# A change to a kernel

A Trainium2 kernel in raw Bass. Each change is traced through the code before it is run; then its result is given, and at the end why.

## The inputs

From the reference program:

~~~python
D_MODEL = 1024
BATCH = 1
SEQ = 256
DEPTH = 2
DEC_BATCH = 8
DEC_SEQ = 4
PAST_LEN = 2048
PAGE_SIZE = 128
N_MIXERS = 2
N_A_LAYERS = (DEPTH + 1) // 2
N_B_LAYERS = DEPTH // 2
S5_GROUP = 16
S5_GROUPS = D_MODEL // S5_GROUP
S5_STATE = 64
S5_DT_MIN = 1e-3
S5_DT_MAX = 1e-1
HG_EXPAND = 128
HG_HEADS = D_MODEL // HG_EXPAND
HG_DK = HG_EXPAND
HG_FDIM = HG_HEADS * HG_DK
HG_DV = D_MODEL // HG_HEADS
HG_CHUNK = 64
PEER_HEADS = 8
PEER_NKEYS = 128
PEER_EXPERTS = PEER_NKEYS * PEER_NKEYS
PEER_TOPK = 16
PEER_DKEY = 256
PEER_HALF = PEER_DKEY // 2
PEER_BLOCK = 256
RMS_EPS = 1e-6
kernel_name = "hybrid_s5_hgrn2_peer_step"
F32 = jnp.float32
~~~

The reference program's inputs, by name, type and shape:

~~~text
x_prompt: float32 [1, 256, 1024]
x_sample: float32 [8, 4, 1024]
state_s5_re: float32 [1, 8, 64, 64]
state_s5_im: float32 [1, 8, 64, 64]
state_hgrn: float32 [1, 8, 8, 128, 128]
norm_mix: float32 [2, 1024]
norm_ffn: float32 [2, 1024]
norm_final: float32 [1024]
s5_lambda_re: float32 [1, 64, 64]
s5_lambda_im: float32 [1, 64, 64]
s5_log_dt: float32 [1, 64]
s5_b_re: float32 [1, 64, 64, 16]
s5_b_im: float32 [1, 64, 64, 16]
s5_c_re: float32 [1, 64, 16, 64]
s5_c_im: float32 [1, 64, 16, 64]
s5_d: float32 [1, 1024]
s5_w_glu: float32 [1, 1024, 2048]
hg_w_in: float32 [1, 1024, 4096]
hg_lower_bounds: float32 [2, 1024]
hg_norm_w: float32 [1, 128]
hg_w_out: float32 [1, 1024, 1024]
peer_w_q: float32 [2, 1024, 2048]
peer_keys1: float32 [2, 128, 128]
peer_keys2: float32 [2, 128, 128]
peer_u: float32 [2, 16384, 1024]
peer_v: float32 [2, 16384, 1024]
~~~

## The kernel

This version passes the check below. Parts that the changes do not touch are left out, as marked.

~~~python
from contextlib import ExitStack
import numpy as np
import concourse.bass as bass
from concourse import mybir
F32 = mybir.dt.float32
F16 = mybir.dt.float16
I32 = mybir.dt.int32
U32 = mybir.dt.uint32
ACT = mybir.ActivationFunctionType
ALU = mybir.AluOpType
AX = mybir.AxisListType
ds = bass.ds
P = 128
D = 1024
KC = D // P
TP, NB, LS = 256, 8, 4
TS = NB * LS
T = TP + TS
# ... lines 19 to 21 left out
QC = 4
HH = 8
CH = 64
NCH = TP // CH
PH, NK, TK = 8, 128, 16
# ... lines 27 to 33 left out
LOWEST = -3.0e38
# ... lines 35 to 39 left out
FIRST, _n = {}, 0
for _name, _c in SEGMENTS:
    FIRST[_name] = _n
# ... lines 43 to 49 left out
ACC = [[(c, 0, 0, T)] for c in range(6)] + \
      [[(0, T, 0, 512 - T), (1, T, 512 - T, 2 * T - 512)], [(2, T, 0, 512 - T), (3, T, 512 - T, 2 * T - 512)]]
class Count:
    def __init__(self, eng, sem):
        self.eng, self.sem, self.n, self.loop = eng, sem, 0, None
    def add(self, ins):
        ins.then_inc(self.sem, 1)
        self.n += 1
        return self.n
    def wait(self, n=None):
        v = self.n if n is None else n
        self.eng.wait_ge(self.sem, v if self.loop is None else v + self.loop)
# ... lines 62 to 69 left out
def build(nc, t_in, t_out):
    with ExitStack() as ctx:
        def sb(name, shape, dt=F32):
            return ctx.enter_context(nc.sbuf_tensor(name, shape, dt))
        def sem(name):
            return ctx.enter_context(nc.semaphore(name))
        big = sb("big", [P, NK * T])
        xT = sb("xT", [P, KC, T])
        hT = sb("hT", [P, KC, T])
# ... lines 79 to 83 left out
        ones = sb("ones", [P, P])
        iota_r = sb("iota_r", [P, NK, GT], F16)
        iota_c = sb("iota_c", [P, NC_])
        epsc = sb("epsc", [P, 1])
        normw = sb("normw", [P, 5, KC])
        std = sb("std", [P, T])
# ... lines 90 to 103 left out
        small = sb("small", [P, 256])
        ps = ctx.enter_context(nc.psum_tensor("ps", [P, 8, 512], F32))
        def bg(off, n):
            return big[:, off:off + n]
# ... lines 108 to 113 left out
        hs_hi = sem("hs_hi")
        hs_lo = sem("hs_lo")
        s_const = sem("s_const")
# ... lines 117 to 123 stand in the diff
        dv = sem("dv")
        x_ready = sem("x_ready")
        norm_sq = sem("norm_sq")
        norm_ss = sem("norm_ss")
        norm_std = sem("norm_std")
        norm_h = sem("norm_h")
# ... lines 130 to 132 left out
        def lo_done(eng, name, i, k):
            lo_half_done(eng, name, i, k, 1)
        def lo_half_done(eng, name, i, k, h):
            eng.wait_ge(lo_pool if name in BY_POOL else lo_dve, i * 2 * RING + (2 * (LO_FIRST[name] + k) + h + 1))
        def block_used(eng, name, i, k):
            eng.wait_ge(used, i * 2 * RING + 2 * (FIRST[name] + k + 1))
        def stream_segment(sp, name, before):
            src, trips = t_in[name], N_BLOCKS[name] // RING
            def load(i, k):
                sp.dma_start(ring[:, k, :], src[i * RING + k]).then_inc(loaded[k], 16)
# ... lines 143 to 151 left out
        def split_hi(act, name, i, k):
            i, k = (i, k) if k < RING else (i + 1, k - RING)
            n0 = FIRST[name]
            act.wait_ge(loaded[k], i * 16 + 16 * (n0 // RING + 1))
            scale = SC
            if name in BY_POOL:
                nc.scalar.activation(ring[:, k, :], ring[:, k, :], ACT.Copy, scale=SC).then_inc(scaled, 1)
                act.wait_ge(scaled, i * RING + (LO_FIRST[name] + k + 1))
                scale = 1.0
            for h in range(2):
                if not (n0 == 0 and isinstance(i, int) and i == 0 and k < 2):
                    act.wait_ge(used, i * 2 * RING + (2 * (n0 + k) - 3 + h))
                cols = slice(h * HALF, (h + 1) * HALF)
                nc.scalar.activation(wsp[:, k % 2, 0, cols], ring[:, k, cols], ACT.Copy,
                                     scale=scale).then_inc(hi_ready, 1)
        def split_lo(eng, name, i, k):
            i, k = (i, k) if k < RING else (i + 1, k - RING)
            for h in range(2):
                eng.wait_ge(hi_ready, i * 2 * RING + (2 * (FIRST[name] + k) + h + 1))
                cols = slice(h * HALF, (h + 1) * HALF)
                hi, lo, w = wsp[:, k % 2, 0, cols], wsp[:, k % 2, 1, cols], ring[:, k, cols]
                if name in BY_POOL:
                    nc.gpsimd.tensor_tensor(lo, w, hi, ALU.subtract).then_inc(lo_pool, 1)
                else:
                    nc.vector.scalar_tensor_tensor(out=lo, in0=w, scalar=SC, in1=hi, op0=ALU.mult,
                                                   op1=ALU.subtract).then_inc(lo_dve, 1)
        def split_pool(g, name):
# ... lines 179 to 200 stand in the diff
                body(trips - 1, False, True)
        def three_passes(out, slot, c, hi, lo, start, stop, **kw):
            w_hi, w_lo = (wsp[:, slot, f, c * P:(c + 1) * P] for f in range(2))
# ... lines 204 to 213 stand in the diff
                    if c % 4 == 3:
                        mm.then_inc(used, 1)
                if after:
                    after(i, k, first)
            per_block(pe, name, None, post, a, b)
        def high_part(c):
            return nc.scalar.activation(hs[:, 0, c, :], hT[:, c, :], ACT.Copy, scale=SC)
# ... lines 221 to 259 stand in the diff
        TAB = [bg(TMPW + 4096 * k, 4096).rearrange("p (q t) -> p q t", q=PAIRS) for k in range(4)]
        bbar = bg(34816, 1024).rearrange("p (r n) -> p r n", r=2)
        craw = bg(35840, 1024).rearrange("p (r n) -> p r n", r=2)
# ... lines 263 to 267 left out
        def s5_take(n):
            nonlocal w0
            w0 += n
            return bg(w0 - n, n)
# ... lines 272 to 458 left out
        def table_done(eng):
            eng.wait_ge(s5_tab_add, tab_add_before(8))
            eng.wait_ge(s5_tab_addv, 16)
        def fill_diag(dst, src, c, done, scale=1.0):
            for g2 in range(2):
# ... lines 464 to 466 left out
                nc.scalar.activation(d, s, ACT.Copy, scale=scale).then_inc(done, 1)
# ... lines 468 to 474 left out
        def s5_pairs_pool(g):
# ... lines 476 to 490 left out
            def body(i, first, last):
                for k in range(8):
                    add_in(i, k, first)
                    if k:
                        mul_out(i, k - 1, first)
                    elif not first:
                        mul_out(i - 1, 7, False)
            s5_trips(g, body)
            mul_out(3, 7, False)
        def s5_pairs_pe(pe):
            def transposes(i, x, first, r):
# ... lines 502 to 504 left out
                for q in range(QC):
                    mm = nc.tensor.transpose(ps[:, r, q * P:(q + 1) * P], bdiag[x][:, r, q * P:(q + 1) * P],
                                             ident[:, :])
                if r:
                    mm.then_inc(s5_tr, 1)
            def c_products(i, k, first):
# ... lines 511 to 517 left out
                for m, (r, (a, b)) in enumerate(((0, (0, 0)), (1, (0, 1)), (2, (1, 1)), (1, (1, 0)))):
                    mm = nc.tensor.matmul(ps[:, 6 + x, 0:TP], cdiag[x][:, r, q * P:(q + 1) * P],
                                          pout[k % 4][a][:, b, :], start=(q == 0 and m == 0),
                                          stop=(q == QC - 1 and m == 3))
                mm.then_inc(s5_cs, 1)
            for r in range(2):
                transposes(0, 0, True, r)
            pe.wait_ge(norm_h, KC)
            def body(i, first, last):
                for k in range(8):
                    x = k // QC
                    if k % QC == 0:
                        pe.wait_ge(s5_trc, i * 4 + 2 * x + 2)
                    if not (first and k < 2):
                        pe.wait_ge(s5_min, i * 16 + 2 * (k - 2) + 2)
                        pe.wait_ge(s5_smp, i * 8 + k - 1)
                    for r in range(2):
                        mm = nc.tensor.matmul(ps[:, 2 + 2 * (k % 2) + r, 0:T], btr[x][:, r, (k % QC) * P:(k % QC + 1) * P],
                                              hT[:, ds(i * 2 + x, 1), :].rearrange("p o t -> p (o t)"),
                                              start=True, stop=True)
                    mm.then_inc(s5_bu, 1)
                    if k >= 3:
                        c_products(i, k - 3, first)
                    elif not first:
                        c_products(i - 1, 5 + k, False)
                    if k in (1, 2):
                        transposes(i, 1, first, k - 1)
                    elif k in (5, 6) and not last:
                        transposes(i + 1, 0, False, k - 5)
# ... lines 547 to 550 left out
        def s5_pairs_act(act):
# ... lines 552 to 557 left out
            def copy_b(i, x, first):
# ... lines 559 to 561 left out
                for r in range(2):
                    nc.scalar.activation(btr[x][:, r, :], ps[:, r, :], ACT.Copy).then_inc(s5_trc, 1)
            def end_of(i, k):
                act.wait_ge(s5_scan, i * 16 + 2 * k + 2)
                nc.scalar.activation(zend[:, :, ds(i * 8 + k, 1)], zsc[k % 2][:, :, TP - 1:TP],
                                     ACT.Copy).then_inc(s5_end, 1)
# ... lines 568 to 571 left out
            def body(i, first, last):
                for k in range(8):
                    x, q = k // QC, k % QC
                    act.wait_ge(s5_bu, i * 8 + k + 1)
                    nc.scalar.activation(
                        ST[:, :, ds(i * 8 + k, 1), TP:T].rearrange("p r o t -> p r (o t)"),
                        ps[:, 2 + 2 * (k % 2):4 + 2 * (k % 2), TP:T], ACT.Copy).then_inc(s5_smp, 1)
                    if k >= 2:
                        end_of(i, k - 2)
                    elif not first:
                        end_of(i - 1, 6 + k)
                    nxt = (i, 1, first) if x == 0 else (i + 1, 0, False)
                    if q == 0 and not (x and last):
                        fill_b(*nxt)
                    elif q == 1:
                        if not first:
                            act.wait_ge(s5_cs, i * 8 + 4 * x - 4)
                        elif x == 0:
                            act.wait_ge(s5_zc, 2)
                        fill_diag(cdiag[x][:, 0:2, :], craw, i * 2 + x, s5_dc)
                        fill_diag(cdiag[x][:, 2:3, :], craw[:, 0:1, :], i * 2 + x, s5_dc, scale=-1.0)
                    elif q == 3 and not (x and last):
                        copy_b(*nxt)
# ... lines 595 to 597 left out
        def s5_pairs_dve(v, cnt):
# ... lines 599 to 627 left out
            def body(i, first, last):
                for k in range(8):
                    mul_in(i, k, first)
                    if k:
                        scan_out(i, k - 1, first)
                    elif not first:
                        scan_out(i - 1, 7, False)
                    if k % QC == 0 and not first:
                        y_prompt(i - 1, k // QC)
                    if last and k % 2:
                        s5_sample_step(v, cnt, 0, k // 2)
# ... lines 639 to 641 left out
        def s5_sample_step(v, cnt, half, s):
# ... lines 643 to 645 left out
            if s == 0:
                v.wait_ge(s5_smp, HQ * half + HQ)
                v.wait_ge(s5_s0, 16)
            else:
                v.wait_ge(s5_rec, 8 * half + 2 * s)
# ... lines 651 to 660 left out
        def s5_samples_dve(v, cnt):
            tt = nc.vector.tensor_tensor
# ... lines 663 to 668 stand in the diff
                in1=ps[:, 7, 0:TP], op0=ALU.mult, op1=ALU.add).then_inc(s5_yp, 1)
            s5_out_dve(v)
# ... lines 671 to 679 left out
        def s5_out_pe(pe):
            def body(i, first):
                for x in range(2):
                    pe.wait_ge(s5_dc, 4 * KC + i * 4 + 2 * x + 2)
                    if first:
                        pe.wait_ge(s5_min, 2 * PAIRS)
                        pe.wait_ge(s5_smp, PAIRS)
                    else:
                        pe.wait_ge(s5_yd, i * 2 + x - 1)
                    for q in range(QC):
                        for r in range(2):
                            mm = nc.tensor.matmul(ps[:, 2 + x, 0:TS], cdiag[x][:, r, q * P:(q + 1) * P],
                                                  ST[:, r, ds(i * 8 + x * QC + q, 1), TP:T].rearrange("p o t -> p (o t)"),
                                                  start=(q == 0 and r == 0), stop=(q == QC - 1 and r == 1))
                    mm.then_inc(s5_y, 1)
# ... lines 695 to 700 left out
        def s5_out_dve(v):
            with v.Fori(0, 4) as i:
                for x in range(2):
                    v.wait_ge(s5_y, i * 2 + x + 1)
                    u = hT[:, ds(i * 2 + x, 1), TP:T].rearrange("p o t -> p (o t)")
                    nc.vector.scalar_tensor_tensor(out=u, in0=u, scalar=dcol[:, ds(i * 2 + x, 1)],
                                                   in1=ps[:, 2 + x, 0:TS], op0=ALU.mult, op1=ALU.add).then_inc(s5_yd, 1)
        def s5_out_act(act):
            def gelu(c):
                act.wait_ge(s5_yp, c + 1)
                act.wait_ge(s5_yd, c + 1)
                u = hT[:, ds(c, 1), :].rearrange("p o t -> p (o t)")
                nc.scalar.activation(u, u, ACT.Gelu).then_inc(s5_g, 1)
            def body(i, first):
                for x in range(2):
                    if first:
                        act.wait_ge(s5_cs, 28 + 4 * x)
                    else:
                        act.wait_ge(s5_y, i * 2 + x - 1)
# ... lines 720 to 725 stand in the diff
            gelu(KC - 1)
            for c in range(KC):
                act.wait_ge(s5_g, c + 1)
                high_part(c).then_inc(hs_hi, 1)
        sig = [bg(TMPW + T * k, T) for k in range(2)]
        gated = [bg(TMPW + 2 * T + T * k, T) for k in range(2)]
        glu_sig = sem("glu_sig")
# ... lines 733 to 744 stand in the diff
                if k % 2:
                    m = k // 2
                    block_used(act, "glu", i, k)
# ... lines 748 to 754 stand in the diff
                low_part(c).then_inc(hs_lo, 1)
            def post(i, k, first):
                if k % 2:
                    m = k // 2
                    v.wait_ge(glu_sig, i * 2 + m + 1)
                    if not first:
                        v.wait_ge(glu_x, i * 2 + m - 1)
                    nc.vector.scalar_tensor_tensor(out=gated[m], in0=zbank(k - 1), scalar=UNSC, in1=sig[m],
                                                   op0=ALU.mult, op1=ALU.mult).then_inc(glu_mul, 1)
# ... lines 764 to 770 stand in the diff
        UT = (UB - UA) // RING
        o = UB * T
        def take(n, dt=None):
            nonlocal o
            a = bg(o, n)
# ... lines 776 to 796 left out
        pq = [sem(f"peer_q{L}") for L in range(2)]
# ... lines 798 to 810 left out
        pmul = [sem(f"peer_mul{L}") for L in range(2)]
        pacc = [sem(f"peer_acc{L}") for L in range(2)]
# ... lines 813 to 819 stand in the diff
                pe.wait_ge(pq[L], i * 4 + k + 1)
                if not (first and k < 2):
                    pe.wait_ge(ptk[L], i * 4 + k - 1)
                for j, (t0, w) in enumerate(TILES):
                    mm = nc.tensor.matmul(ps[0:w, k % 2, j * NK:(j + 1) * NK], qbuf[k % 2][:, t0:t0 + w],
                                          keysT[:, L, k % 2, :], start=True, stop=True)
                mm.then_inc(psc[L], 1)
            def after(i, k, first):
                if k:
# ... lines 829 to 845 stand in the diff
        def peer_topk_dve(v, cnt, L):
            vv = nc.vector
            states_out(v, L)
            for b in range(2 * PH):
# ... lines 850 to 858 left out
                for j, (_, w) in enumerate(TILES):
                    s = ps[0:w, b % 2, j * NK:(j + 1) * NK]
                    ins = vv.match_replace(rest[j][0:w, :], val[0:w, j, f, h, 0:8], s, LOWEST)
                    if j == 2:
                        ins.then_inc(ptk[L], 1)
# ... lines 864 to 911 left out
        def peer_gates_dve(v, cnt, L):
# ... lines 913 to 920 left out
            for j, (t0, w) in enumerate(TILES):
# ... lines 922 to 927 left out
                for m, (dst, sign) in enumerate(((neg_i1T, -1.0), (i2T, 1.0))):
                    vv.tensor_scalar(dst[:, t0:t0 + w], ps[:, m, 0:w], sign, None, ALU.mult).then_inc(ptc[L], 1)
# ... lines 930 to 942 left out
        def peer_u_pe(pe, L, part, a=0, b=None):
            if part == "ua":
                pe.wait_ge(pq[L], 16)
            off = 0 if part == "ua" else UA
            def free(i, k, first):
                if not (first and part == "ua"):
                    pe.wait_ge(pge[L], i * 4 + (off + k - 3))
            project(pe, f"{part}{L}", free, None, a, b)
        def peer_u_act(act, L, part, a=0, b=None):
            if part == "ua":
                states_out(act, L)
            elif a:
                act.wait_ge(ptr[L], 9)
            off = 0 if part == "ua" else UA
            def post(i, k, first):
# ... lines 958 to 964 stand in the diff
        def spread_loop(eng, body):
            for x in range(2):
                body(0, x, True)
            with eng.Fori(1, GROUPS // 2) as i:
                for x in range(2):
                    body(i, x, False)
        def of_tokens(a, i, x):
            return a[:, None, ds(i * (2 * GT) + x * GT, GT)].to_broadcast([P, NK, GT])
        def peer_g_act(act, L):
            act.wait_ge(used, 2 * FIRST[f"v{L}"])
            def body(i, x, first):
                act.wait_ge(pdf[L], i * 2 + x + 1)
                if not first:
                    act.wait_ge(pG[L], i * 2 + x - 1)
                nc.scalar.activation(hot1[x].rearrange("p j t -> p (j t)"),
                                     ps[:, 4 + 2 * x:6 + 2 * x, :].rearrange("p b n -> p (b n)"),
                                     ACT.Abs).then_inc(pab[L], 1)
                act.wait_ge(pab[L], i * 2 + x + 1)
                nc.scalar.activation(hot1[x], hot1[x], ACT.Relu, bias=1.0, scale=-1.0).then_inc(phA[L], 1)
            spread_loop(act, body)
        def peer_g_dve(v, L):
# ... lines 986 to 988 left out
            v.wait_ge(used, 2 * FIRST[f"v{L}"])
# ... lines 990 to 994 left out
            def body(i, x, first):
                if not (first and x == 0):
                    v.wait_ge(poh[L], i * 6 + 3 * x)
                vv.tensor_tensor(hot2, iota_r[:, :, :], of_tokens(i2T, i, x), ALU.is_equal).then_inc(poh[L], 1)
                if not first:
                    v.wait_ge(pG[L], i * 2 + x - 1)
                v.wait_ge(poh[L], i * 6 + 3 * x + 1)
                for f, gate in enumerate((gate_hi, gate_lo)):
                    vv.tensor_tensor(hot2g[x][f], hot2, of_tokens(gate, i, x), ALU.mult).then_inc(poh[L], 1)
                if x:
                    mul(i, 0)
                elif not first:
                    mul(i - 1, 1)
            spread_loop(v, body)
            mul(GROUPS // 2 - 1, 1)
        def peer_g_pe(pe, L):
            pe.wait_ge(ptc[L], 6)
            pe.wait_ge(pge[L], NK)
            def difference(i, x, first):
# ... lines 1014 to 1017 left out
                for b in range(2):
                    out = ps[:, 4 + 2 * x + b, :]
                    nc.tensor.matmul(out, ident_h[:, :], iota_r[:, b * nh:(b + 1) * nh, :], start=True, stop=False)
                    mm = nc.tensor.matmul(out, ident_h[:, :],
                                          of_tokens(neg_i1T, i, x)[:, 0:nh, :], start=False, stop=True)
                mm.then_inc(pdf[L], 1)
            def body(i, x, first, last=False):
                if not last:
                    difference(i, x + 1, first and x == 0)
                if not first:
                    pe.wait_ge(pmul[L], i * 2 + x - 1)
                pe.wait_ge(phA[L], i * 2 + x + 1)
                pe.wait_ge(poh[L], i * 6 + 3 * x + 3)
                for s in range(GT):
                    out = ps[:, 2 * x + s // 4, (s % 4) * NK:(s % 4 + 1) * NK]
                    for f in range(2):
                        mm = nc.tensor.matmul(out, hot1[x][:, :, s], hot2g[x][f][:, :, s], start=(f == 0), stop=(f == 1))
                mm.then_inc(pG[L], 1)
# ... lines 1036 to 1043 left out
        def peer_v_pe(pe, L):
            def post(i, k, first):
                pe.wait_ge(pal[L], i * RING + k + 1)
                hi, lo = asp[:, k % 2, 0, :], asp[:, k % 2, 1, :]
                for c in range(KC):
                    if c % 4 == 0:
                        lo_half_done(pe, f"v{L}", i, k, c // 4)
                    for bank, col, t0, w in ACC[c]:
                        mm = three_passes(ps[:, bank, col:col + w], k % 2, c, hi[:, t0:t0 + w], lo[:, t0:t0 + w],
                                          first and k == 0 and c < 6, False, skip_group_check=True)
                    if c % 4 == 3:
                        mm.then_inc(used, 1)
            per_block(pe, f"v{L}", None, post)
        def act_block(i, k):
            i, k = (i, k) if k < RING else (i + 1, k - RING)
            return act3[:, ds(i * RING + k, 1), :].rearrange("p o t -> p (o t)")
# ... lines 1060 to 1068 stand in the diff
                split_lo(v, name, i, k)
                v.wait_ge(pah[L], i * RING + k + 1)
                nc.vector.tensor_tensor(asp[:, k % 2, 1, :], act_block(i, k), asp[:, k % 2, 0, :],
                                        ALU.subtract).then_inc(pal[L], 1)
            per_block(v, f"v{L}", split, lambda i, k, first: None)
        def peer_x_dve(v, L):
            v.wait_ge(used, 2 * (FIRST[f"v{L}"] + NK))
            for c in range(KC):
                for bank, col, t0, w in ACC[c]:
                    nc.vector.scalar_tensor_tensor(out=xT[:, c, t0:t0 + w], in0=ps[:, bank, col:col + w], scalar=UNSC,
                                                   in1=xT[:, c, t0:t0 + w], op0=ALU.mult,
                                                   op1=ALU.add).then_inc(pacc[L], 1)
            v.wait_ge(pacc[L], 10)
            v.sem_inc(x_ready, 1)
# ... lines 1083 to 1085 left out
        def h3(a):
            return a.rearrange("p (h t) -> p h t", h=HH)
        Bc, K_, Q_, VT, GS, QM, QI, KM, KD, D1 = (unit(k) for k in range(10))
# ... lines 1089 to 1117 left out
        hg_ev = sem("hg_evac")
# ... lines 1119 to 1150 left out
        hg_x = sem("hg_x")
        def hg_masks_pool(g):
            g.wait_ge(x_ready, 2)
            step = [0]
            def L_(ins):
                ins.then_inc(hg_mask, 1)
# ... lines 1157 to 1189 left out
            cnt.link(vv.memset(carry[:, TP:T:LS], 0.0))
        def hg_lb_act(act):
            act.wait_ge(hg_lbm, 2)
# ... lines 1193 to 1224 stand in the diff
                    act.wait_ge(hg_m, 4)
                nc.scalar.activation(vtok[j][0:w, :], ps[0:w, 0:2, :].rearrange("p b n -> p (b n)"),
                                     ACT.Copy).then_inc(hg_tvc, 1)
# ... lines 1228 to 1230 left out
            nc.scalar.activation(qsp[:, 0], h3(QI)[:, :, TP:T], ACT.Copy, scale=SC).then_inc(hg_qh, 1)
            act.wait_ge(hg_s0, 16)
            def state_hi(h):
                if h >= 2:
                    act.wait_ge(hg_o, h - 1)
                nc.scalar.activation(ssp[h % 2][0], ss[:, h], ACT.Copy, scale=SC).then_inc(hg_sh, 1)
            state_hi(0)
            for h in range(HH):
# ... lines 1239 to 1241 left out
                for b in range(NB):
                    nc.scalar.activation(ss[:, h, b], ss[:, h, b], ACT.Copy,
                                         scale=dec[:, h, NCH + b:NCH + b + 1]).then_inc(hg_dc, 1)
                act.wait_ge(hg_o, h + 1)
                nc.scalar.activation(h3(O_)[:, h, 0:TP], ps[:, 6 + h % 2, 0:TP], ACT.Copy).then_inc(hg_oc, 1)
                nc.scalar.activation(h3(O_)[:, h, TP:T], ps[:, 6 + h % 2, TP:T], ACT.Copy,
                                     scale=UNSC).then_inc(hg_oc, 1)
                act.wait_ge(hg_oc, 2 * h + 2)
# ... lines 1250 to 1262 stand in the diff
            v.wait_ge(hg_ev, 8)
            for h in range(HH):
                cnt.add(vv.tensor_scalar(h3(Bc)[:, h, :], h3(Bc)[:, h, :], oml[:, h:h + 1], lb[:, h:h + 1],
                                         ALU.mult, ALU.add))
            cnt.wait()
            vv.tensor_scalar(Bc, Bc, F_LEAST, None, ALU.max).then_inc(hg_f, 1)
            cnt.link(tt(h3(K_), h3(K_), oml[:, :, None].to_broadcast([P, HH, T]), ALU.mult))
            v.wait_ge(hg_log, 1)
            for h in range(HH):
                vv.tensor_tensor_scan(h3(CU)[:, h, :], carry[:, :], h3(Bc)[:, h, :], 0.0, ALU.mult,
# ... lines 1273 to 1286 left out
            v.wait_ge(hg_ev, 16)
            for dst, src in ((QI, Q_), (QM, Q_), (KM, K_), (KD, K_)):
                tt(dst, dst, src, ALU.mult).then_inc(hg_m, 1)
# ... lines 1290 to 1332 left out
            def finish(h):
# ... lines 1334 to 1339 left out
                o = h3(O_)[:, h, :]
                vv.scalar_tensor_tensor(out=o, in0=o, scalar=nwv[:, 0:1], in1=h3(GS)[:, h, :], op0=ALU.mult,
                                        op1=ALU.mult).then_inc(hg_gate, 1)
            state_lo(0)
            for h in range(HH):
# ... lines 1345 to 1347 left out
                    v.wait_ge(hg_kvs, h - 1)
                sh = [TS, NB, P]
                tt(vb[h % 2][0:TS], vtok[2][0:TS, None, h * P:(h + 1) * P].to_broadcast(sh),
# ... lines 1351 to 1356 stand in the diff
            v.wait_ge(hg_gate, HH)
            for h in range(HH):
                v.wait_ge(hg_bc, h + 1)
                tt(hT[:, h, :], h3(O_)[:, h, :], ps[:, 4 + h % 4, 0:T], ALU.mult).then_inc(hg_h, 1)
                if h:
                    v.wait_ge(hs_hi, 3 * KC + h)
                    low_part(h - 1).then_inc(hs_lo, 1)
            v.wait_ge(hs_hi, 4 * KC)
            low_part(KC - 1).then_inc(hs_lo, 1)
            def post(i, k, first):
                block_used(v, "wout", i, k)
# ... lines 1368 to 1374 stand in the diff
            mm_, tr = nc.tensor.matmul, nc.tensor.transpose
            pe.wait_ge(hg_ev, 32)
            pe.wait_ge(hg_m, 4)
            for j, (t0, w) in enumerate(TILES):
                if j:
                    pe.wait_ge(hg_tvc, j)
                for h in range(HH):
                    mm = tr(ps[0:w, h // 4, (h % 4) * P:(h % 4 + 1) * P], h3(VT)[:, h, t0:t0 + w], ident[:, :])
                mm.then_inc(hg_tv, 1)
                if j:
                    pe.wait_ge(hg_tkc, j)
                for h in range(HH):
                    mm = tr(ps[0:w, 2 + h // 4, (h % 4) * P:(h % 4 + 1) * P], h3(KD)[:, h, t0:t0 + w], ident[:, :])
                mm.then_inc(hg_tk, 1)
            for j, (t0, w) in enumerate(TILES):
                if j == 2:
                    pe.wait_ge(hg_p, 2)
                for h in range(HH):
                    mm = mm_(ps[0:w, 4 + 2 * (j % 2) + h // 4, (h % 4) * w:(h % 4 + 1) * w],
                             h3(KM)[:, h, t0:t0 + w], h3(QM)[:, h, t0:t0 + w], start=True, stop=True)
                mm.then_inc(hg_s, 1)
            pe.wait_ge(hg_tvc, 3)
            pe.wait_ge(hg_tkc, 3)
            for c in range(NCH):
# ... lines 1399 to 1401 left out
                for h in range(HH):
                    mm = mm_(ps[:, 2 * (c % 2) + h // 4, (h % 4) * P:(h % 4 + 1) * P],
                             ktok[j][r0:r0 + CH, h * P:(h + 1) * P], vtok[j][r0:r0 + CH, h * P:(h + 1) * P],
                             start=True, stop=True)
                mm.then_inc(hg_kv, 1)
# ... lines 1407 to 1413 left out
            for h in range(HH):
# ... lines 1415 to 1427 left out
                for b in range(NB):
# ... lines 1429 to 1431 left out
                    for s_, q_ in ((s_hi, q_hi), (s_hi, q_lo), (s_lo, q_hi)):
                        mm = mm_(ps[:, bank, a:a + LS], s_, q_, start=False, stop=False, skip_group_check=True)
                mm.then_inc(hg_o, 1)
# ... lines 1435 to 1438 left out
                for half in range(2):
                    mm = mm_(ps[:, b0 + half, :], ktok[2][0:TS, h * P:(h + 1) * P],
                             vb[h % 2][0:TS, 4 * half:4 * half + 4, :].rearrange("p b v -> p (b v)"),
                             start=True, stop=True)
                mm.then_inc(hg_kvs, 1)
# ... lines 1444 to 1448 left out
            pe.wait_ge(hg_oc, 2 * HH)
            for h in range(HH):
                if h >= 4:
# ... lines 1452 to 1460 stand in the diff
                sp.dma_start(par[:, k, :], t_in[n]).then_inc(s5_in, 16)
            sp.dma_start(s5w, t_in["s5b"]).then_inc(s5_in, 16)
            sp.dma_start(craw, t_in["s5c"]).then_inc(s5_in, 16)
            sp.dma_start(dcol[:, :], t_in["s5d"]).then_inc(s5_in, 16)
            sp.dma_start(normw[:, :, :], t_in["normw"]).then_inc(s_par, 16)
            sp.dma_start(xT[:, :, :], t_in["xT"]).then_inc(s_x, 16)
            sp.dma_start(keysT[:, :, :, :], t_in["keysT"]).then_inc(s_keys, 16)
            sp.dma_start(lbr[:, :, :], t_in["lbr"]).then_inc(hg_in, 16)
            sp.dma_start(nwv[:, :], t_in["hgnw"]).then_inc(hg_in, 16)
            before = None
# ... lines 1471 to 1479 stand in the diff
            def L_(ins):
                ins.then_inc(s_const, 1)
                n[0] += 1
                g.wait_ge(s_const, n[0])
# ... lines 1484 to 1487 left out
            L_(nc.gpsimd.memset(ones[:, :], 1.0))
            L_(nc.gpsimd.memset(epsc[:, :], EPS))
# ... lines 1490 to 1496 left out
            g.wait_ge(s5_fin, 4)
            g.dma_start(t_out["s5f"], fin5.rearrange("p r q b -> p (r q b)")).then_inc(out_s5, 16)
            split_pool(g, "wq0")
# ... lines 1500 to 1507 stand in the diff
            g.dma_start(t_out["hgs"], ss.rearrange("p h b v -> p (h b v)")).then_inc(out_hgs, 16)
            split_pool(g, "wq1")
            split_pool(g, "ua1")
            g.wait_ge(out_s5, 16)
            g.wait_ge(out_hgp, 16)
            g.wait_ge(out_hgs, 16)
# ... lines 1514 to 1525 stand in the diff
                peer_tr_pe(pe, L)
# ... lines 1527 to 1533 stand in the diff
        @block.scalar
# ... lines 1535 to 1547 stand in the diff
                peer_u_act(act, L, "ub", 0, UT)
# ... lines 1549 to 1555 stand in the diff
        @block.vector
        def _(v):
# ... lines 1558 to 1560 left out
            v.wait_ge(s_const, 7)
# ... lines 1562 to 1580 left out
def host_layout(i):
# ... lines 1582 to 1592 left out
    glu = cols(f["s5_w_glu"][0])
    win = cols(f["hg_w_in"][0])
# ... lines 1595 to 1621 left out
OUTS = {"y": (P, KC, T), "s5f": (P, 2 * PAIRS * 9), "hgp": (P, HH * P), "hgs": (P, HH * NB * P)}
def kernel(**inputs):
# ... lines 1624 to 1629 left out
    t_out = {k: nc.dram_tensor("out_" + k, s, F32, kind="ExternalOutput").ap() for k, s in OUTS.items()}
# ... lines 1631 to 1638 left out
~~~

## The check

Each version is built for the chip and then run in the instruction-level simulator with its race detector on. The run must end, and the outputs must be finite and agree with the reference within bounds. A version can fail by a data race, a semaphore race, a deadlock, NaN or inf, wrong values, a read of memory that it has not written, or a refusal by the build. The simulator fills memory that was never written with NaN and refuses most reads of bytes that still belong to an earlier tile.

## Change 1, to the kernel above

~~~diff
--- before.py
+++ after.py
@@ -117,7 +117,7 @@
         s_x = sem("s_x")
         s_par = sem("s_par")
         s_keys = sem("s_keys")
-        out_y = sem("out_y")
+        out_y = [sem(f"out_y{k}") for k in range(2)]
         out_s5 = sem("out_s5")
         out_hgp = sem("out_hgp")
         out_hgs = sem("out_hgs")
@@ -179,22 +179,26 @@
             with g.Fori(0, N_BLOCKS[name] // RING) as i:
                 for k in range(RING):
                     split_lo(g, name, i, k)
-        def per_block(eng, name, split, post, a=0, b=None):
+        def per_block(eng, name, split, post, a=0, b=None, ahead=0, following=()):
             trips = N_BLOCKS[name] // RING
             b = trips if b is None else b
             def body(i, first, last):
                 for k in range(RING):
                     if split and not (last and k >= 2):
                         split(eng, name, i, k + 2)
+                    elif split and k - 2 < len(following):
+                        split(eng, following[k - 2], 0, k - 2)
                     post(i, k, first)
             if split and a == 0:
-                split(eng, name, 0, 0)
-                split(eng, name, 0, 1)
+                for k in range(ahead, 2):
+                    split(eng, name, 0, k)
             if a == 0:
                 body(0, True, trips == 1)
                 a = 1
             end = b - 1 if b == trips else b
-            if a < end:
+            if a + 1 == end:
+                body(a, False, False)
+            elif a < end:
                 with eng.Fori(a, end) as i:
                     body(i, False, False)
             if b == trips and a < b:
@@ -204,10 +208,12 @@
             nc.tensor.matmul(out, w_hi, hi, start=start, stop=False, **kw)
             nc.tensor.matmul(out, w_hi, lo, start=False, stop=False, **kw)
             return nc.tensor.matmul(out, w_lo, hi, start=False, stop=stop, **kw)
-        def project(pe, name, wait_bank, after=None, a=0, b=None):
+        def project(pe, name, wait_bank, after=None, a=0, b=None, inputs=None):
             def post(i, k, first):
                 wait_bank(i, k, first)
                 for c in range(KC):
+                    if inputs is not None and first and k == 0:
+                        pe.wait_ge(hs_lo, KC * inputs + c + 1)
                     if c % 4 == 0:
                         lo_half_done(pe, name, i, k, c // 4)
                     mm = three_passes(zbank(k), k % 2, c, hs[:, 0, c, :], hs[:, 1, c, :], c == 0, c == KC - 1)
@@ -221,39 +227,53 @@
         def low_part(c):
             return nc.vector.scalar_tensor_tensor(out=hs[:, 1, c, :], in0=hT[:, c, :], scalar=SC,
                                                   in1=hs[:, 0, c, :], op0=ALU.mult, op1=ALU.subtract)
-        def norm_act(act, k, sq_at):
-            if k:
-                act.wait_ge(x_ready, k)
+        def x_chunk(eng, k, c):
+            if k == 0:
+                eng.wait_ge(s_x, 16)
+            elif k == 1:
+                eng.wait_ge(glu_x, c + 1)
+            elif k == 3:
+                eng.wait_ge(hg_x, c + 1)
             else:
-                act.wait_ge(s_const, 7)
-            nc.scalar.activation(bg(sq_at, KC * T), xT[:, :, :].rearrange("p c t -> p (c t)"),
-                                 ACT.Square).then_inc(norm_sq, 1)
+                eng.wait_ge(pacc[k // 2 - 1], sum(len(ACC[m]) for m in range(c + 1)))
+        def square(c):
+            return bg(T * c, T)
+        def norm_bank(k):
+            return ps[:, 6 if k in (2, 4) else 0, 0:T]
+        def norm_act(act, k, following=None):
+            nc.scalar.activation(small[:, 176 + k:177 + k], epsc[:, 0:1], ACT.Sqrt)
+            for c in range(KC):
+                x_chunk(act, k, c)
+                nc.scalar.activation(square(c), xT[:, c, :], ACT.Square).then_inc(norm_sq, 1)
             act.wait_ge(norm_ss, k + 1)
-            nc.scalar.activation(std[:, :], ps[:, 0, 0:T], ACT.Sqrt, bias=epsc[:, 0:1],
+            nc.scalar.activation(std[:, :], norm_bank(k), ACT.Sqrt, bias=epsc[:, 0:1],
                                  scale=1.0 / D).then_inc(norm_std, 1)
+            if following:
+                split_hi(act, following, 0, 1)
             if 0 < k < 4:
                 for c in range(KC):
                     act.wait_ge(norm_h, KC * k + c + 1)
                     high_part(c).then_inc(hs_hi, 1)
-        def norm_pe(pe, k, sq_at):
-            pe.wait_ge(norm_sq, k + 1)
-            if k == 0:
-                pe.wait_ge(s_const, 7)
+        def norm_pe(pe, k):
             for c in range(KC):
-                mm = nc.tensor.matmul(ps[:, 0, 0:T], ones[:, :], bg(sq_at + c * T, T),
-                                      start=(c == 0), stop=(c == KC - 1))
+                pe.wait_ge(norm_sq, KC * k + c + 1)
+                mm = nc.tensor.matmul(norm_bank(k), ones[:, :], square(c), start=(c == 0), stop=(c == KC - 1))
             mm.then_inc(norm_ss, 1)
         def norm_dve(v, cnt, k):
             v.wait_ge(norm_std, k + 1)
             cnt.link(nc.vector.reciprocal(std[:, :], std[:, :]))
+            before = {1: 1, 2: 2, 3: 4}.get(k)
+            def low(c):
+                v.wait_ge(hs_hi, before * KC + c + 1)
+                low_part(c).then_inc(hs_lo, 1)
             for c in range(KC):
                 nc.vector.scalar_tensor_tensor(out=hT[:, c, :], in0=xT[:, c, :], scalar=normw[:, k, c:c + 1],
                                                in1=std[:, :], op0=ALU.mult, op1=ALU.mult).then_inc(norm_h, 1)
-            if 0 < k < 4:
-                before = {1: 1, 2: 2, 3: 4}[k] * KC
-                for c in range(KC):
-                    v.wait_ge(hs_hi, before + c + 1)
-                    low_part(c).then_inc(hs_lo, 1)
+                if before and c >= 2:
+                    low(c - 2)
+            if before:
+                low(KC - 2)
+                low(KC - 1)
         ST = bg(0, 2 * PAIRS * T).rearrange("p (r q t) -> p r q t", r=2, q=PAIRS)
         TMPW = 2 * PAIRS * T
         DIAG = QC * (P + 2 * GH)
@@ -663,6 +683,8 @@
             smp = ST[:, :, :, TP:T].rearrange("p r q (b s) -> p r q b s", b=NB)
             for s in range(LS):
                 s5_sample_step(v, cnt, 1, s)
+            for k in range(2):
+                split_lo(v, "glu", 0, k)
             v.wait_ge(s5_cs, PAIRS)
             nc.vector.scalar_tensor_tensor(
                 out=hT[:, KC - 1, 0:TP], in0=hT[:, KC - 1, 0:TP], scalar=dcol[:, KC - 1:KC],
@@ -720,6 +742,8 @@
                     fill_diag(cdiag[x][:, 0:2, :], craw, i * 2 + x, s5_dc)
                     if x or not first:
                         gelu(i * 2 + x - 1)
+            for k in range(2):
+                split_hi(act, "glu", 0, k)
             body(0, True)
             with act.Fori(1, 4) as i:
                 body(i, False)
@@ -733,12 +757,11 @@
         glu_mul = sem("glu_mul")
         glu_x = sem("glu_x")
         def glu_pe(pe):
-            pe.wait_ge(hs_lo, KC)
             pe.wait_ge(s5_min, 2 * PAIRS)
             def free(i, k, first):
                 if k % 2 == 0 and not first:
                     pe.wait_ge(glu_mul, i * 2 + k // 2 - 1)
-            project(pe, "glu", free)
+            project(pe, "glu", free, inputs=0)
         def glu_act(act):
             act.wait_ge(s5_y, KC)
             def post(i, k, first):
@@ -748,7 +771,7 @@
                     if not first:
                         act.wait_ge(glu_mul, i * 2 + m - 1)
                     nc.scalar.activation(sig[m], zbank(k), ACT.Sigmoid, scale=UNSC).then_inc(glu_sig, 1)
-            per_block(act, "glu", split_hi, post)
+            per_block(act, "glu", split_hi, post, ahead=2, following=["wq0"])
         def glu_dve(v):
             for c in range(KC):
                 v.wait_ge(hs_hi, c + 1)
@@ -764,7 +787,7 @@
                     v.wait_ge(glu_mul, i * 2 + m + 1)
                     x = xT[:, ds(i * 2 + m, 1), :].rearrange("p o t -> p (o t)")
                     nc.vector.tensor_tensor(x, x, gated[m], ALU.add).then_inc(glu_x, 1)
-            per_block(v, "glu", split_lo, post)
+            per_block(v, "glu", split_lo, post, ahead=2)
             v.wait_ge(glu_x, KC)
             v.sem_inc(x_ready, 1)
         act3 = big[:, :].rearrange("p (j t) -> p j t", j=NK)
@@ -813,7 +836,6 @@
         pah = [sem(f"peer_act_hi{L}") for L in range(2)]
         pal = [sem(f"peer_act_lo{L}") for L in range(2)]
         def peer_query_pe(pe, L):
-            pe.wait_ge(hs_lo, KC * (2, 5)[L])
             if L == 0:
                 pe.wait_ge(s_keys, 16)
             def scores(i, k, first):
@@ -829,17 +851,19 @@
                     scores(i, k - 1, first)
                 elif not first:
                     scores(i - 1, 3, False)
-            project(pe, f"wq{L}", lambda i, k, first: None if first else pe.wait_ge(pq[L], i * 4 + k - 3), after)
+            project(pe, f"wq{L}", lambda i, k, first: None if first else pe.wait_ge(pq[L], i * 4 + k - 3), after,
+                    inputs=(1, 4)[L])
             scores(3, 3, False)
         def peer_query_act(act, L):
             n0 = FIRST[f"wq{L}"]
             def post(i, k, first):
+                if first and k == 0:
+                    act.wait_ge(hs_lo, KC * (2, 5)[L])
                 block_used(act, f"wq{L}", i, k)
                 if not (first and k < 2):
                     act.wait_ge(psc[L], i * 4 + k - 1)
                 nc.scalar.activation(qbuf[k % 2], zbank(k), ACT.Copy, scale=UNSC).then_inc(pq[L], 1)
-            act.wait_ge(hs_lo, KC * (2, 5)[L])
-            per_block(act, f"wq{L}", split_hi, post)
+            per_block(act, f"wq{L}", split_hi, post, ahead=2, following=[f"ua{L}"] * 2)
         def states_out(eng, L):
             for o_ in ((out_s5,), (out_hgp, out_hgs))[L]:
                 eng.wait_ge(o_, 16)
@@ -958,7 +982,8 @@
                 block_used(act, f"{part}{L}", i, k)
                 nc.scalar.activation(act3[:, ds(i * RING + (off + k), 1), :].rearrange("p o t -> p (o t)"), zbank(k),
                                      ACT.Gelu, scale=UNSC).then_inc(pge[L], 1)
-            per_block(act, f"{part}{L}", split_hi, post, a, b)
+            per_block(act, f"{part}{L}", split_hi, post, a, b, ahead=2,
+                      following=[f"ub{L}" if part == "ua" else f"v{L}"] * 2)
         def peer_u_dve(v, L, a=0, b=None):
             per_block(v, f"ub{L}", split_lo, lambda i, k, first: None, a, b)
         GROUPS = T // GT
@@ -1060,9 +1085,13 @@
         def peer_v_act(act, L):
             act.wait_ge(pmul[L], GROUPS)
             def split(act, name, i, k):
-                split_hi(act, name, i, k)
+                if name != f"v{L}":
+                    split_hi(act, name, i, k)
+                    return
+                if not (isinstance(i, int) and i == 0 and k < 2):
+                    split_hi(act, name, i, k)
                 nc.scalar.activation(asp[:, k % 2, 0, :], act_block(i, k), ACT.Copy).then_inc(pah[L], 1)
-            per_block(act, f"v{L}", split, lambda i, k, first: None)
+            per_block(act, f"v{L}", split, lambda i, k, first: None, following=["win"] if L == 0 else [])
         def peer_v_dve(v, L):
             v.wait_ge(pmul[L], GROUPS)
             def split(v, name, i, k):
@@ -1193,32 +1222,35 @@
             for k in (1, 2):
                 nc.scalar.activation(lt[k], lt[k], ACT.Exp).then_inc(hg_lbe, 1)
         def hg_in_pe(pe):
-            pe.wait_ge(hs_lo, 3 * KC)
-            project(pe, "win", lambda i, k, first: None if first else pe.wait_ge(hg_ev, i * 4 + k - 3))
-        def hg_evac_act(act, part, fns):
-            n0 = FIRST["win"]
+            project(pe, "win", lambda i, k, first: None if first else pe.wait_ge(hg_ev, i * 4 + k - 3),
+                    inputs=2)
+        def hg_evac_act(act, trip, fns):
             def post(i, k, first):
                 block_used(act, "win", i, k)
                 for dst, fn, scale in fns:
-                    ins = nc.scalar.activation(h3(dst)[:, ds(i * 4 + (k - 8 * part), 1), :].rearrange("p o t -> p (o t)"),
+                    ins = nc.scalar.activation(h3(dst)[:, (4 * trip + k) % HH, :],
                                                zbank(k), fn, scale=scale * UNSC)
                 ins.then_inc(hg_ev, 1)
-            per_block(act, "win", split_hi, post, 2 * part, 2 * part + 2)
+            per_block(act, "win", split_hi, post, trip, trip + 1, ahead=2)
         def hg_act(act):
             act.wait_ge(x_ready, 2)
-            hg_evac_act(act, 0, [(Bc, ACT.Sigmoid, 1.0), (K_, ACT.Sigmoid, -1.0)])
+            for trip in range(2):
+                hg_evac_act(act, trip, [(Bc, ACT.Sigmoid, 1.0), (K_, ACT.Sigmoid, -1.0)])
+            hg_evac_act(act, 2, [(Q_, ACT.Silu, 1.0)])
+            hg_evac_act(act, 3, [(Q_, ACT.Silu, 1.0)])
             act.wait_ge(hg_f, 1)
             nc.scalar.activation(Bc, Bc, ACT.Ln).then_inc(hg_log, 1)
-            hg_evac_act(act, 1, [(Q_, ACT.Silu, 1.0)])
+            hg_evac_act(act, 4, [(VT, ACT.Copy, 1.0)])
             act.wait_ge(hg_cum, 8)
             nc.scalar.activation(QI, CU, ACT.Exp).then_inc(hg_e, 1)
             act.wait_ge(hg_d, 2)
             nc.scalar.activation(QM, D1, ACT.Exp).then_inc(hg_e, 1)
+            hg_evac_act(act, 5, [(VT, ACT.Copy, 1.0)])
             nc.scalar.activation(KM, D1, ACT.Exp, scale=-1.0).then_inc(hg_e, 1)
             act.wait_ge(hg_d, 4)
             nc.scalar.activation(KD, Bc, ACT.Exp).then_inc(hg_e, 1)
-            hg_evac_act(act, 2, [(VT, ACT.Copy, 1.0)])
-            hg_evac_act(act, 3, [(GS, ACT.Silu, 1.0)])
+            hg_evac_act(act, 6, [(GS, ACT.Silu, 1.0)])
+            hg_evac_act(act, 7, [(GS, ACT.Silu, 1.0)])
             for j, (_, w) in enumerate(TILES):
                 act.wait_ge(hg_tv, j + 1)
                 if j == 0:
@@ -1250,13 +1282,16 @@
                 if h >= 2:
                     act.wait_ge(hg_ssq, h - 1)
                 nc.scalar.activation(sq[h % 2], h3(O_)[:, h, :], ACT.Square).then_inc(hg_sq, 1)
+                if h == HH - 2:
+                    for k in range(2):
+                        split_hi(act, "wout", 0, k)
             act.wait_ge(hg_ssq, HH)
             nc.scalar.activation(rstd_h, ps[0:HH, 2, 0:T], ACT.Sqrt, bias=epsc[0:HH, 0:1],
                                  scale=1.0 / P).then_inc(hg_rs, 1)
             for c in range(KC):
                 act.wait_ge(hg_h, c + 1)
                 high_part(c).then_inc(hs_hi, 1)
-            per_block(act, "wout", split_hi, lambda i, k, first: None)
+            per_block(act, "wout", split_hi, lambda i, k, first: None, ahead=2, following=["wq1"])
         def hg_dve(v, cnt):
             vv = nc.vector
             tt = vv.tensor_tensor
@@ -1351,6 +1386,8 @@
                    bmask[0:TS, :, None].to_broadcast(sh), ALU.mult).then_inc(hg_vb, 1)
                 if h:
                     finish(h - 1)
+            for k in range(2):
+                split_lo(v, "wout", 0, k)
             finish(HH - 1)
             v.wait_ge(hg_rs, 1)
             vv.reciprocal(rstd_h, rstd_h).then_inc(hg_ri, 1)
@@ -1368,7 +1405,7 @@
                 x = xT[:, ds(i * 4 + k, 1), :].rearrange("p o t -> p (o t)")
                 vv.scalar_tensor_tensor(out=x, in0=zbank(k), scalar=UNSC, in1=x, op0=ALU.mult,
                                         op1=ALU.add).then_inc(hg_x, 1)
-            per_block(v, "wout", split_lo, post)
+            per_block(v, "wout", split_lo, post, ahead=2)
             v.wait_ge(hg_x, 8)
             v.sem_inc(x_ready, 1)
         def hg_pe(pe):
@@ -1452,9 +1489,7 @@
                     pe.wait_ge(hg_h, h - 3)
                 mm_(ps[:, 4 + h % 4, 0:T], spread_h[0:HH, h, :], rstd_h, start=True, stop=True).then_inc(hg_bc, 1)
             pe.wait_ge(hg_h, HH)
-            pe.wait_ge(hs_lo, 4 * KC)
-            project(pe, "wout", lambda i, k, first: None if first else pe.wait_ge(hg_x, i * 4 + k - 3))
-        SQP = 0
+            project(pe, "wout", lambda i, k, first: None if first else pe.wait_ge(hg_x, i * 4 + k - 3), inputs=3)
         @block.sync
         def _(sp):
             for k, n in enumerate(("lam_re", "lam_im", "log_dt")):
@@ -1471,9 +1506,12 @@
             for n, _ in SEGMENTS:
                 stream_segment(sp, n, before)
                 before = n
-            sp.wait_ge(norm_h, 5 * KC)
-            sp.dma_start(t_out["y"], hT[:, :, :]).then_inc(out_y, 16)
-            sp.wait_ge(out_y, 16)
+            for half in range(2):
+                c = slice(half * KC // 2, (half + 1) * KC // 2)
+                sp.wait_ge(norm_h, 4 * KC + c.stop)
+                sp.dma_start(t_out["y"][:, c, :], hT[:, c, :]).then_inc(out_y[half], 16)
+            for half in range(2):
+                sp.wait_ge(out_y[half], 16)
         @block.gpsimd
         def _(g):
             n = [0]
@@ -1500,8 +1538,8 @@
             split_pool(g, "ua0")
             g.wait_ge(x_ready, 2)
             g.dma_start(ss.rearrange("p h b v -> p (h b v)"), t_in["hgs0"]).then_inc(hg_s0, 16)
+            split_pool(g, "win")
             hg_masks_pool(g)
-            split_pool(g, "win")
             g.wait_ge(hg_S, 4)
             g.dma_start(t_out["hgp"], sall[3].rearrange("p h v -> p (h v)")).then_inc(out_hgp, 16)
             g.wait_ge(hg_Ss, 8)
@@ -1514,12 +1552,12 @@
         @block.tensor
         def _(pe):
             pe.wait_ge(s_const, 7)
-            norm_pe(pe, 0, SQP)
+            norm_pe(pe, 0)
             s5_pairs_pe(pe)
             s5_out_pe(pe)
             glu_pe(pe)
             for L in range(2):
-                norm_pe(pe, 2 * L + 1, SQP)
+                norm_pe(pe, 2 * L + 1)
                 peer_query_pe(pe, L)
                 peer_u_pe(pe, L, "ua")
                 peer_u_pe(pe, L, "ub", 0, UT)
@@ -1527,7 +1565,7 @@
                 peer_u_pe(pe, L, "ub", UT)
                 peer_g_pe(pe, L)
                 peer_v_pe(pe, L)
-                norm_pe(pe, 2 * L + 2, SQP)
+                norm_pe(pe, 2 * L + 2)
                 if L == 0:
                     hg_in_pe(pe)
                     hg_pe(pe)
@@ -1535,13 +1573,12 @@
         def _(act):
             act.wait_ge(s_const, 7)
             s5_params_act(act)
-            act.wait_ge(s_x, 16)
-            norm_act(act, 0, SQP)
+            norm_act(act, 0)
             s5_pairs_act(act)
             s5_out_act(act)
             glu_act(act)
             for L in range(2):
-                norm_act(act, 2 * L + 1, SQP)
+                norm_act(act, 2 * L + 1, f"wq{L}")
                 peer_query_act(act, L)
                 peer_u_act(act, L, "ua")
                 peer_exp_act(act, L)
@@ -1549,7 +1586,7 @@
                 peer_u_act(act, L, "ub", UT)
                 peer_g_act(act, L)
                 peer_v_act(act, L)
-                norm_act(act, 2 * L + 2, SQP)
+                norm_act(act, 2 * L + 2, "win" if L == 0 else None)
                 if L == 0:
                     hg_lb_act(act)
                     hg_act(act)
~~~

### Trace

1. Hunks in order.
 - `out_y` becomes two semaphores.
 - `per_block` gains `ahead` and `following`, and runs a single middle trip unrolled.
 - `project` gains per-chunk `hs_lo` waits.
 - `norm_*` work chunk by chunk: squares in `big`, banks 0 or 6, a dummy Sqrt into `small`, and `low` interleaved.
 - The `glu` splits 0 and 1 move into the s5 tail, on ACT and DVE.
 - `wq`, `ua`, `ub`, `v`, `win` and `wout` splits are hoisted into the preceding segment.
 - `peer_v_act` skips `split_hi` for blocks 0 and 1.
 - `win` evacuation goes trip by trip and is reordered around Ln and Exp.
 - `split_pool(g, "win")` moves ahead of `hg_masks_pool`.
 - `y` leaves in two DMAs.

2. Is every block split exactly once and in order? `hi_ready` is counted globally by `FIRST`. ACT issues glu 0,1 in `s5_out_act`, then 2..15 from `ahead=2`. In the last trip, k=2 gives `following[0]` = wq0 block 0; k=3 has 1 < 1 false and gives nothing. `norm_act(..., "wq0")` gives block 1. The last wq0 trip gives ua0 0,1; ua0 gives ub0 0,1; the second ub0 call reaches `b == trips` and gives v0 0,1. The v0 tail gives win 0 and norm 2 gives win 1. `wout` 0,1 come at `h == HH - 2`, wq1 0 in the wout tail, wq1 1 in norm 3. For v1, `following=[]` and norm 4 gets None. No gap or duplicate.

3. In `peer_v_act`, `split(0,0)` and `split(0,1)` skip `split_hi` but still increment `pah`. Body 0 passes k+2 = 2..5, so `k < 2` is false. In the loop `i` is not an int. The name "win" returns without `pah`, so `pal` and `pah` still match. For k=2 the asp slot is guarded by `used >= 2*(n0+2)-3+1`, meaning block 0 is fully used.

4. Can a hoisted split block? At k=2 of a last trip, the split of next block 0 needs `loaded[0]`, hence current block 0's low split, and `used >= 2*n0-3+h`, which is current block 2. Besides `pal` in v and the `scores` waits ahead of it in wq, PE's block 2 needs its hi (already split), its lo, and, outside v, a bank freed by an earlier trip's evacuation. It does not need post(2). The steady body has the same shape: `split(k+2)` before `post(k)`. For `wq1` and `win`, inside `split_pool` Pool waits only on `hi_ready`; it reaches them behind earlier waits such as `x_ready`, `hg_S` and `hg_Ss`. No cycle.

5. Single trips of `win`: trip 0 has a=0, b=1, so body 0 runs, then a=1, end=1, stop. Trip 1: end=2, `a + 1 == end`, body 1. Trip 7: b=8=trips, end=7, so only body(7, False, True). Destinations are `(4*trip+k) % 8`: trips 0 and 1 cover heads 0..7, and each later pair does the same. `hg_ev` still reaches 8, 16, 24, 32 in the same meaning.

6. Does the new Ln position cause a cycle? DVE needs `hg_ev` 8 for `hg_f`, available after trip 1; ACT waits `hg_f` after trip 3. `hg_cum` needs `hg_log`, issued before trip 4. `hg_e` order is unchanged. VT is `unit(3)`, apart from Bc, QI, QM and D1. The placement of `CU` is left out.

7. Pool now splits all of `win` before the masks. ACT waits `hg_lbm` in `hg_lb_act` before `hg_act`. If Pool raised `hg_lbm` inside `hg_masks_pool`, that would be a cycle; the incrementing line is left out. The mask code shown increments `hg_mask`, and the nearby `cnt.link(vv.memset(carry...` is DVE code, so no printed line makes the cycle.

8. Per-chunk `hs_lo`: inputs 0..4 give waits 1..8, 9..16, 17..24, 25..32, 33..40 for glu, wq0, win, wout, wq1. `low(c)` waits `hs_hi` at 8, 16 and 32 plus c+1, consistent with wout taking 25..32. May glu write PSUM after only `hs_lo >= 1`? `high_part(0)` follows `gelu(KC - 1)`, which waits `s5_yp` 8 and `s5_yd` 8, so the s5 reads are over.

9. Norm 1 looks sharp. PE writes bank 0 once `norm_sq >= 9`, which needs only `glu_x >= 1`. In the last glu trip, ACT's strongest wait is `glu_mul >= 6`, so the seventh multiply may still read `zbank(0)`. Is that bank 0? `zbank` is left out, but wq bounds it. Scores for k=2 go to bank 0 after block 3, and the next `zbank(0)` write at i=1 waits only `pq >= 1`, not `ptk`. Were `zbank(0)` bank 0, unread scores would be overwritten in the version that passes. The same holds for bank 1 with k=3's scores. Different banks do not collide, so norm 1 is clear, and norm 3 against wout likewise.

10. Norms 2 and 4 use bank 6 while DVE drains ACC banks 0..5. Prefix sums of `ACC` are 1..6, 8, 10, matching `pacc`. A later project writing bank 6 waits `hs_lo`, hence `norm_std`. Bank 6's earlier `pdf` data was read before `pmul` completed.

11. Squares cover `big` 0..2303. In norm 1, `sig` and `gated` start at TMPW = 18432. In norm 2, `pacc >= 1` follows all v use of act3. In norm 3, `hg_x >= 1` follows all `hg_h` on DVE. Removed waits: `s_const` stays at the ACT and PE block starts; `s_x` is in `x_chunk`. The `hs` rewrite for each norm waits on `norm_ss`, behind earlier projects in PE's completion order.

12. DVE's `split_lo` of glu 0,1 waits `hi_ready` 1..4. ACT issues those before its `s5_out_act` body, which alone needs the later `s5_yp`. For wout, ACT reaches the split after Square(6); DVE runs finish(6) before its own split, and only finish(7) follows. No cycle.

13. The early v split writes `wsp` before the G stage, which writes `hot1` and `hot2g`. Whether these alias is left out; so are the other users of `small` columns 176..180. Nothing printed shows an overlap.

14. Output: `norm_h` 36 covers chunks 0..3 and 40 covers 4..7; DVE then writes only disjoint chunks. Each DMA has its own semaphore, as the Trainium skill's DMA page advises for transfers in flight together.

15. Weighing: no printed line yields a fault. The riskiest new access is norm 1's early bank-0 write, closed by the `scores` and `pq` waits that exclude `zbank` from banks 0 and 1. Remaining doubt rests on unseen aliases of `wsp`, `CU` and `small`. The forecast is a pass.

Verdict before the run: it passes the check (chance of passing: 75 in 100).

### Result

The version passed the check.

## Why change 1 passed

A near version deadlocked:

~~~text
DeadlockException: Deadlock detected!
simulate(): machine quiescent with 15 timeline(s) still parked — deadlock:
  Core 0: DVE waits for ACT, ACT waits for DVE.
  The program has branches, so an instruction said to be still to come may never run.
  Core 0: DVE is stuck at I-10981 (TensorScalarPtr, kernel.py:176): hi_ready (Sem105) is 0 and must be >= 1. ACT I-7579 (Activation, ke
~~~

From that version to this one:

~~~diff
--- before.py
+++ after.py
@@ -743,7 +743,7 @@
                     if x or not first:
                         gelu(i * 2 + x - 1)
-            body(0, True)
             for k in range(2):
                 split_hi(act, "glu", 0, k)
+            body(0, True)
             with act.Fori(1, 4) as i:
                 body(i, False)
~~~

The easiest place to break is the handover between the S5 tail and `glu`. On DVE, `s5_samples_dve` now runs `split_lo(v, "glu", 0, k)` before `s5_out_dve(v)`. `split_lo` first waits `hi_ready >= 1`, and only ACT's `split_hi` raises that.

On ACT, `body(0, True)` reaches `gelu(0)` at x = 1, which waits `s5_yd >= 1`. All `s5_yd` increments come from `s5_out_dve`, behind DVE's split. With DVE's split where it is, ACT must therefore issue both `split_hi` calls before `gelu(0)`, and the passing version, which issues them before `body(0, True)`, does. Those calls cannot wait back on DVE: for `n0 == 0`, i = 0 and k < 2 the `used` wait is skipped, leaving `loaded[k]`.

The near version differs only in calling `body(0, True)` first. Its message has DVE stuck at I-10981, a TensorScalarPtr, with `hi_ready` 0 where 1 is needed, and ACT and DVE waiting for each other. ACT's own wait is cut off in the message; it is likely `s5_yd` in `gelu(0)`. The rule comes from the code: each queue runs its waits in program order, so an increment behind a blocked wait never arrives.

On a chip. No chip run of this version is shown, and a pass in the simulator leaves that open.

The trace in hindsight. The forecast was right. Step 12 decided it: ACT's `split_hi` stands before the `s5_out_act` body. Its reason is false: "body, which alone needs the later `s5_yp`". The trips call only `gelu(0)` to `gelu(6)`, needing `s5_yp` 1 to 7; the eighth is needed by `gelu(KC - 1)` after the loop. What the body needs from behind DVE's split is `s5_yd`, from 1 upward.

Step 15 named norm 1's bank 0 as riskiest, while the order in step 12 is where the near version fell. Step 9 rested on an inference about the left-out `zbank`. Steps 6, 7 and 13 left open `CU`, `hg_lbm`, and the aliases of `wsp` and `small`; the pass settles them for the simulator only.

To carry over. When a split or prefetch is hoisted into an earlier phase on two engines, list each wait that the producer meets before the hoisted instruction. None may need an increment that the consumer issues after its own hoisted wait.
